# Four-block hybrid sequence model over 1024 prompt and 32 decode tokens

A Trainium2 kernel in raw Bass, and a series of changes to it. Each change is traced through the code, then its result is given.

The kernel carries 1056 tokens, in three tiles of 352, through four residual blocks: a convolution, recurrence and spatial-gating mixer, a gated convolution mixer, and an MLP after each. A plan of units drives PE. Matmul operands are split into high and low parts by ScalarE, VectorE and GpSimd, and unit results rotate through six PSUM banks, while banks `M0` and `M1` serve norms, gates, transposes and spatial steps. Every engine has its own block of code, PE, ScalarE and VectorE walk the same unit numbers, and counting semaphores such as `evac_d`, `x_new` and `o_pe` order them. In the last block the residual is finished in nine pieces of up to 128 tokens; PE transposes each piece with `out_rows`, ScalarE and VectorE copy it out of PSUM, and DMA stores it.

## The inputs

The reference program's inputs, by name, type and shape:

~~~text
x_prompt: float32 [1, 1024, 1024]
x_sample: float32 [1, 32, 1024]
cache_b_conv: float32 [1, 1, 3, 512]
state_b_h: float32 [1, 1, 512]
cache_c_conv: float32 [1, 1, 2, 1024]
norm_mix_pre: float32 [2, 1024]
norm_mix_post: float32 [2, 1024]
norm_ffn_pre: float32 [2, 1024]
norm_ffn_post: float32 [2, 1024]
w_in_even: float32 [1, 1024, 2048]
a_v_gain: float32 [1, 512]
a_w_s: float32 [1, 4, 128, 128]
a_b_s: float32 [1, 4, 128]
b_conv_w: float32 [1, 4, 512]
b_conv_b: float32 [1, 512]
b_wa: float32 [1, 8, 64, 64]
b_ba: float32 [1, 512]
b_wx: float32 [1, 8, 64, 64]
b_bx: float32 [1, 512]
b_lambda: float32 [1, 512]
w_out_even: float32 [1, 1024, 1024]
c_w_in: float32 [1, 1024, 3072]
c_conv_w: float32 [1, 3, 1024]
c_w_out: float32 [1, 1024, 1024]
mlp_up: float32 [2, 1024, 4096]
mlp_down: float32 [2, 4096, 1024]
~~~

## The kernel

This version passes the check below. Parts that the changes do not touch are left out, as marked.

~~~python
from collections import namedtuple
from contextlib import ExitStack
import concourse.bass as bass
from concourse import mybir
P = 128
D = 1024
SEQ = 1024
DEC = 32
TOK = SEQ + DEC
NT = 3
TT = TOK // NT
KC = D // P
FF = 4096
GROUPS = FF // D
HALF = D // 2
HC = HALF // P
EPS = 1e-6
CB = 4
CC = 3
NJ = 4
JW = TT // NJ
NB = 6
M0, M1 = 6, 7
V_GAIN, V_CONV_B, V_BIAS, V_LAMBDA, V_H0 = 0, 64, 80, 92, 96
V_CONV_C, V_VALUE, V_ROWS = 100, 124, 128
V_FIRST = 16
G_MIX_PRE, G_FFN_PRE, G_MIX_POST, G_FFN_POST = 0, 2, 4, 6
PRE_GAIN = [G_MIX_PRE, G_FFN_PRE, G_MIX_PRE + 1, G_FFN_PRE + 1]
POST_GAIN = [G_MIX_POST, G_FFN_POST, G_MIX_POST + 1, G_FFN_POST + 1]
T_CONV_B, T_H, T_CONV_C, T_COLS = 0, 24, 32, 64
LB = (CB - 1) + SEQ + (CB - 1) + DEC
LV = LB - (CB - 1)
LT = LV // 3
LS = SEQ + CB - 1
PB = (CC - 1) + SEQ + (CC - 1) + DEC
PS = SEQ + CC - 1
F32 = mybir.dt.float32
F32R = mybir.dt.float32r
ALU = mybir.AluOpType
ACT = mybir.ActivationFunctionType
Unit = namedtuple("Unit", "load t src kind m")
Load = namedtuple("Load", "name row col slot free first")
EVEN_COLS = [8, 9, 10, 11, 4, 5, 6, 7, 12, 13, 14, 15, 0, 1, 2, 3]
EVEN_KINDS = ["xb"] * 4 + ["v"] * 4 + ["gb"] * 4 + ["u"] * 4
ROTATING = ("p0", "p1", "p2")
# ... lines 46 to 48 left out
    def oldest():
        return min(ROTATING, key=lambda s: -1 if freed[s] is None else freed[s])
    def load(name, row, col, slot, free):
        loads.append([name, row, col, slot, free, None])
        return len(loads) - 1
# ... lines 54 to 85 left out
    def entry():
        b = len(units) - 12
        return [("ha", b + 3), ("hb", b + 7), (None, None), (None, None)]
# ... lines 89 to 127 left out
def build(nc, A, O):
    UNITS, LOADS, START, OUT = plan()
    N_UNITS, N_LOADS = len(UNITS), len(LOADS)
    BLOCK = [o + 12 for o in OUT]
# ... lines 132 to 139 left out
    SCALAR_OUT = ("eo", "oo")
# ... lines 141 to 150 left out
    with ExitStack() as ctx:
# ... lines 152 to 160 left out
        def sem(name):
            return ctx.enter_context(nc.semaphore(name))
        CH = KC * TOK
# ... lines 164 to 234 left out
        def chunk_buf(bufs, c):
            return bufs[(0 if c < 2 else 2) + c % 2]
        def tiles3(buf):
            return buf[:, :].rearrange("p (k n) -> p k n", k=KC)
        def pt(buf, c, t):
            return buf[:, c * TOK + t * TT:c * TOK + t * TT + TT]
        def part(buf, k0, k1, t, c0=0, c1=TT):
            return tiles3(buf)[:, k0:k1, t * TT + c0:t * TT + c1]
        def rstd_wide(t, n, c0=0, c1=TT):
            return rstd[:, t * TT + c0:t * TT + c1].unsqueeze(1).to_broadcast([P, n, c1 - c0])
        def vec(i, rows=P):
            return vecs[0:rows, i:i + 1]
        def gain(g, k):
            return vec(V_GAIN + g * KC + k)
# ... lines 249 to 265 left out
        W = [w_views(l.slot, i) for i, l in enumerate(LOADS)]
# ... lines 267 to 271 left out
        SLOTS = ROTATING + ("s", "x", "ha", "hb")
        fill = [sum(LOADS[j].slot == l.slot for j in range(i)) for i, l in enumerate(LOADS)]
        x_save = [nc.dram_tensor(f"x_save{u}", [P, CH], F32, kind="Internal").ap() for u in range(4)]
        ps = ctx.enter_context(nc.psum_tensor("ps", [P, 8, 512], F32))
        def bank(n):
            return ps[:, n % NB, 0:TT]
# ... lines 278 to 366 left out
        def wait(eng, s, n):
            if n > 0:
                eng.wait_ge(s, n)
        NORM = {}
        for b in range(4):
            for i, (what, t) in enumerate([("post", 0), ("post", 1), ("pre", 0), ("post", 2), ("pre", 1), ("pre", 2)]
                                          if b < 3 else [("post", 0), ("post", 1), ("post", 2)]):
                NORM[b, what, t] = 6 * b + i
        COLS_STEP = {("post", 0): (4, 5), ("post", 1): (8, 6), ("pre", 0): (10, 6), ("post", 2): (13, 3),
                     ("pre", 1): (16, 2), ("pre", 2): (20, 4)}
        SPREAD_STEP = {("post", 0): (5, 3), ("post", 1): (9, 5), ("pre", 0): (13, 1), ("post", 2): (14, 4),
                       ("pre", 1): (17, 5), ("pre", 2): (21, 6)}
        COL_AT, SPREAD_AT = {}, {}
        for b, what, t in NORM:
            if (b, what, t) != (3, "post", 2):
                COL_AT[BLOCK[b] + COLS_STEP[what, t][0], COLS_STEP[what, t][1]] = (b, what, t)
                SPREAD_AT[BLOCK[b] + SPREAD_STEP[what, t][0], SPREAD_STEP[what, t][1]] = (b, what, t)
        OUT_LAST = [b + 4 * t + 3 for b in BLOCK for t in range(NT)] + [b - 1 for b in BLOCK]
        FIRST_TWO = [s + i for s in START[1:] for i in range(2)]
        EARLY_LOW = [UNITS[s].load + i for s in START[1:] for i in (2, 3)]
        GATE_STEPS = (((10, 5), (11, 0), (11, 3), (11, 6), (12, 1), (12, 4)),
                      ((16, 1), (16, 4), (16, 7), (17, 2), (17, 4), (17, 7)),
                      ((22, 1), (22, 4), (22, 7), (23, 2), (23, 4), (23, 7)),
                      ((29, 1), (29, 4), (29, 7), (30, 2), (30, 4), (30, 7)))
        CONV_AT = (8, 10, 14, 21)
        DECAY_AT = (12, 17, 23, 30)
        SCAN_AT = (13, 18, 24, 31)
        SPATIAL_FIRST = 30
        SPATIAL_BANK = [M1, M1] + [M0, M1] * 5
        GATE_AT = {at: (j, i) for j, steps in enumerate(GATE_STEPS) for i, at in enumerate(steps)}
        VALUE_AT = {(16 + 3 * c + (i + 1) // 2, (5, 1, 5)[i]): (c, i) for c in range(HC) for i in range(3)}
        SPATIAL_AT = {(SPATIAL_FIRST + i, 3): i for i in range(3 * HC)}
        SMALL_AT = set(GATE_AT) | set(VALUE_AT)
        MIX = [4, 5, 6, 7, 0, 1, 2, 3]
        TMP_NO = {n: i for i, n in enumerate(n for n, u in enumerate(UNITS) if u.kind in ("k2", "k0"))}
        UNIT_OF = {(u.kind, u.m, u.t): n for n, u in enumerate(UNITS) if u.kind in ("k1", "k2", "k0")}
        def out_piece(i):
            t, s = i // 3, i % 3
            n = P if s < 2 else TT - 2 * P
            rows = part(x_old, 0, KC, t, s * P, s * P + P) if s < 2 else tiles3(x_hi_raw)[:, :, t * P:t * P + P]
            return t, s * P, n, rows
        block = ctx.enter_context(nc.Block())
        @block.sync
        def _(sp):
            def source(l):
                name, i = LOADS[l].name
                w = A[name][i]
                return w[LOADS[l].row:LOADS[l].row + D, LOADS[l].col * P:LOADS[l].col * P + P]
# ... lines 415 to 424 left out
            def save(u, t):
                sp.dma_start(part(x_save[u], 0, KC, t), part(f, 0, KC, t)).then_inc(x_saved, 16)
            xp = A["x_prompt"][0].rearrange("(n p) d -> p n d", p=P)
            for n in range(SEQ // P):
# ... lines 429 to 448 left out
            for l in range(4, N_LOADS):
                for b in range(3):
                    i = entry[b + 1]
                    if l in (i + 1, i + 4, i + 5):
                        t = (i + 1, i + 4, i + 5).index(l)
                        sp.wait_ge(x_new, 6 * b + 2 * t + 2)
                        save(b + 1, t)
                load(l)
# ... lines 457 to 468 left out
                if LOADS[l].slot == "x" and LOADS[l].col == 3:
                    b = START.index(max(s for s in START if s <= LOADS[l].free))
                    sp.wait_ge(x_saved, 48 * (b + 1))
                    for t in range(NT):
                        sp.dma_start(part(x_old, 0, KC, t), part(x_save[b], 0, KC, t)).then_inc(x_back[t], 16)
            yp = O["y_prompt"][0].rearrange("n (k c) -> n k c", c=P)
            ys = O["y_sample"][0].rearrange("n (k c) -> n k c", c=P)
# ... lines 476 to 489 left out
        def _(pool):
            nc.gpsimd.memset(ident[:, :], 0.0).then_inc(consts, 1)
            pool.wait_ge(consts, 1)
            nc.gpsimd.affine_select(out=ident[:, :], in_=ident[:, :], compare_op=ALU.not_equal, fill=1.0, base=0,
                                    pattern=[[-1, P]], channel_multiplier=1).then_inc(consts, 1)
            nc.gpsimd.memset(ones[:, :], 1.0).then_inc(consts, 1)
            nc.gpsimd.memset(eps[:, :], EPS).then_inc(consts, 1)
            nc.gpsimd.memset(xb_pad[:, :, 0:CB - 1], 0.0).then_inc(zeros, 1)
            r = V_FIRST
            for name, n in VEC_SRC:
                flat = A[name][0] if name in ("state_b_h", "b_conv_w", "c_conv_w") else A[name]
                pool.dma_start(vec_rows[r:r + n, :], flat.rearrange("r (c p) -> (r c) p", p=P)).then_inc(v_in2, 16)
                r += n
            r = 0
            for name, n in VEC_CACHES:
                pool.dma_start(cache_rows[r:r + n, :], A[name][0, 0].rearrange("r (c p) -> (r c) p", p=P)
                               ).then_inc(v_in2, 16)
                r += n
            pool.wait_ge(x0_t, 8)
            pool.wait_ge(row_ss, 8)
            nc.gpsimd.memset(gate_w[:, :, :, :], 0.0).then_inc(zeros, 1)
            pool.wait_ge(ws_ok, 1)
            nc.gpsimd.memset(ws_t[64:P, :, 0:64], 0.0).then_inc(ws_masked, 1)
            pool.wait_ge(ws_masked, 1)
            pool.wait_ge(pe_unit, START[2])
            for c in range(2):
                nc.gpsimd.memset(cp[c][:, 0:CC - 1], 0.0).then_inc(czeros, 1)
            for n in TMP_NO:
                u = UNITS[n]
                c, t = u.m, u.t
                if u.kind == "k2":
                    if (c, t) == (2, 0):
                        pool.wait_ge(x_saved, 48 * 3)
                        pool.wait_ge(x_ready, 24 * 3)
                        for i in (2, 3):
                            nc.gpsimd.memset(cp[i][:, 0:CC - 1], 0.0).then_inc(czeros, 1)
                    if c >= 4 and t == 0:
                        pool.wait_ge(cconv, 6 * (c - 1))
                        pool.wait_ge(ctails, 2 * (c - 1))
                    pool.wait_ge(evac_d, evac_no[UNIT_OF["k1", c, t]] + 1)
                    pool.wait_ge(evac_d, evac_no[n] + 1)
                    for (o0, w, tok, smp) in tile_pieces(t):
                        dst = (PS + CC - 1) if smp else (CC - 1 + tok)
                        ins = nc.gpsimd.tensor_tensor(chunk_buf(cp, c)[:, dst:dst + w], tmp[n % 3][:, o0:o0 + w],
                                                      chunk_buf(cg, c)[:, tok:tok + w], ALU.mult)
                    ins.then_inc(y_mul, 1)
                else:
                    y = chunk_buf(cy, c)[:, t * TT:(t + 1) * TT]
                    pool.wait_ge(cconv, 6 * c + 6)
                    pool.wait_ge(evac_d, evac_no[n] + 1)
                    nc.gpsimd.tensor_tensor(y, tmp[n % 3][:, :], y, ALU.mult).then_inc(y_mul, 1)
                    pool.wait_ge(y_mul, TMP_NO[n] + 1)
                    pool.wait_ge(y_high, 3 * c + t + 1)
                    nc.gpsimd.tensor_tensor(pt(h_lo, c, t), y, pt(h_hi, c, t).bitcast(F32),
                                            ALU.subtract).then_inc(y_ready, 1)
        @block.tensor
        def _(pe):
            EVEN_ORDER = (4, 5, 6, 7, 0, 1, 2, 3)
            IN_ORDER = tuple(range(KC))
            def unit(n):
                u = UNITS[n]
                X = u.src == "X"
# ... lines 552 to 607 left out
            def col_sums(b, what, t):
                n = NORM[b, what, t]
                if what == "post":
                    pe.wait_ge(f_acc, 24 * b + 12 + 4 * (t + 1))
                else:
                    pe.wait_ge(x_acc, 3 * b + t + 1)
                wait(pe, rooted, n)
                for j in range(NJ):
                    c0 = t * TT + j * JW
                    last = nc.tensor.matmul(ps[0:JW, M0, j:j + 1], sq_sum[:, c0:c0 + JW], ones[:, 0:1],
                                            start=True, stop=True)
                last.then_inc(col, 1)
            def spread(b, what, t):
                n = NORM[b, what, t]
                pe.wait_ge(inverted, n + 1)
                wait(pe, rs_ready, n)
                for j in range(NJ):
                    last = nc.tensor.transpose(ps[:, M1, j * JW:(j + 1) * JW],
                                               rcol[0:JW, j:j + 1].to_broadcast([JW, P]), ident[0:JW, 0:JW])
                last.then_inc(bc, 1)
# ... lines 628 to 645 left out
            def gate(j, n):
# ... lines 647 to 654 left out
                nc.tensor.matmul(ps[:, M0, 0:LT], gate_w[:, g, j, :], xc[j % 2][:, t * LT:(t + 1) * LT],
                                 start=True, stop=True).then_inc(gate_pe, 1)
            def values_to_rows(c, part_no):
                if part_no == 0:
# ... lines 659 to 661 left out
                if part_no < 2:
                    for n in range(4):
                        m = 4 * part_no + n
                        last = nc.tensor.transpose(ps[:, M1, n * P:(n + 1) * P], gelu[c % 2][:, m * P:(m + 1) * P],
                                                   ident[:, :])
                else:
                    last = nc.tensor.transpose(ps[0:DEC, M1, 0:P], gelu[c % 2][:, SEQ:TOK], ident[:, :])
                last.then_inc(vt_pe, 1)
            def spatial(n):
# ... lines 671 to 675 left out
                if n == 2:
                    pe.wait_ge(gate_act, 24)
                wait(pe, sgu_ok, n if n < 2 else n - 1)
                if part_no < 2:
                    for i in range(4):
                        last = nc.tensor.matmul(ps[:, a, i * P:(i + 1) * P],
                                                v_tok[:, 4 * part_no + i, h * P:(h + 1) * P], ws_t[:, h, :],
                                                start=True, stop=True)
                else:
                    last = nc.tensor.matmul(ps[:, a, 0:DEC], v_tok_s[:, h * P:(h + 1) * P], ws_t[0:DEC, h, 0:DEC],
                                            start=True, stop=True)
                last.then_inc(sgu_pe, 1)
            def keep_warm(a):
                for i in range(2):
                    nc.tensor.matmul(ps[:, a, 0:P], ident[:, :], ones[:, :], start=True, stop=True)
            def out_rows(i, a):
                t, c0, n, rows = out_piece(i)
                pe.wait_ge(x_new, 18 + i + 1)
                for k in range(KC):
                    if (i, k) == (8, 4):
                        pe.wait_ge(x_new, 18 + 10)
                    c = k * TOK + t * TT + c0
                    last = nc.tensor.transpose(ps[0:n, a + k // 4, (k % 4) * P:(k % 4 + 1) * P], f[:, c:c + n],
                                               ident[:, :])
                last.then_inc(o_pe, 1)
            X_BLOCK_AT = {(0, 3): (3, M0), (0, 7): (4, 4), (1, 4): (5, M0), (2, 0): (6, 4), (2, 5): (7, M0)}
            def between(n, i):
                if n < START[1]:
                    if (n, i) in X_BLOCK_AT:
                        m, a = X_BLOCK_AT[n, i]
                        if m == 3:
                            pe.wait_ge(c_ok, 1)
                        if m == 4:
# ... lines 709 to 721 left out
                    if (n, i) == (4, 3):
# ... lines 723 to 725 left out
                        nc.tensor.transpose(ps[:, M1, P:P + CACHE_ROWS], cache_rows[:, :],
                                            ident[0:CACHE_ROWS, 0:CACHE_ROWS]).then_inc(c_t, 1)
                    if (n, i) == (3, 7):
                        pe.wait_ge(x0_a, 7)
# ... lines 730 to 754 left out
                if (n, i) == (START[3] + 30, 3):
                    pe.wait_ge(tails, 4 * HC)
                    pe.wait_ge(ctails, 2 * KC)
                    nc.tensor.transpose(ps[0:T_COLS, M0, 0:P], tail[:, :], ident[:, :]).then_inc(t_pe, 1)
                if (n, i) == (BLOCK[3] + 10, 2):
                    pe.wait_ge(rs_ready, NORM[3, "post", 1] + 1)
                    out_rows(0, M0)
                if (n, i) == (BLOCK[3] + 10, 6):
# ... lines 763 to 765 left out
            for i in range(2):
                nc.tensor.matmul(ps[:, 5, 0:TT], tmp[0][:, 0:P], tmp[0][:, :], start=True, stop=True)
            pe.wait_ge(consts, 4)
            x_block(0, 0)
            x_block(1, 2)
            pe.wait_ge(v_in, 16)
            nc.tensor.transpose(ps[:, M1, 0:V_FIRST], vec_rows[0:V_FIRST, :], ident[0:V_FIRST, 0:V_FIRST]
                                ).then_inc(c_t, 1)
            x_block(2, 4)
            for n in range(N_UNITS):
                unit(n)
            B = BLOCK[3]
            pe.wait_ge(evac_d, evac_no[B + 7] + 1)
            out_rows(2, 0)
            pe.wait_ge(o_a, 2)
            col_sums(3, "post", 2)
            spread(3, "post", 2)
            pe.wait_ge(evac_d, evac_no[B + 9] + 1)
            out_rows(3, 2)
            pe.wait_ge(evac_d, evac_no[B + 11] + 1)
            out_rows(4, 4)
            pe.wait_ge(rs_ready, NORM[3, "post", 2] + 1)
            out_rows(5, M0)
            for i, a in LAST_ROWS:
                pe.wait_ge(o_a, i - 3)
                keep_warm(a)
                out_rows(i, a)
        @block.scalar
        def _(act):
            def high(l):
                act.wait_ge(w_in[LOADS[l].slot], (32 if LOADS[l].slot in ("ha", "hb") else 16) * (fill[l] + 1))
                nc.scalar.copy(W[l][0], W[l][2]).then_inc(w_high, 1)
            def rs_root(b, what, t):
                n = NORM[b, what, t]
                act.wait_ge(col, n + 1)
                wait(act, inverted, n)
                nc.scalar.activation(root[0:JW, :], ps[0:JW, M0, 0:NJ], ACT.Sqrt, bias=eps[0:JW, 0:1],
                                     scale=1.0 / D).then_inc(rooted, 1)
            def rs_copy(b, what, t):
                act.wait_ge(bc, NORM[b, what, t] + 1)
                nc.scalar.copy(rstd[:, t * TT:(t + 1) * TT], ps[:, M1, 0:TT]).then_inc(rs_ready, 1)
            def x_squares(u, t):
                for h in range(2):
                    act.wait_ge(x_new, 6 * (u - 1) + 2 * t + h + 1)
                    nc.scalar.activation(part(x_old, 4 * h, 4 * h + 4, t), part(f, 4 * h, 4 * h + 4, t),
                                         ACT.Square).then_inc(x_sq, 1)
            def x_part(u, t, k0, k1):
                for k in range(k0, k1):
                    if u > 0:
                        act.wait_ge(x_new, 6 * (u - 1) + 2 * t + k // 4 + 1)
                    nc.scalar.activation(pt(x_hi, k, t), pt(f, k, t), ACT.Identity,
                                         scale=gain(PRE_GAIN[u], k)).then_inc(x_high, 1)
# ... lines 818 to 841 left out
            def up_unit(n):
# ... lines 843 to 846 left out
                nc.scalar.copy(pt(h_hi, u.m, u.t), tmp[n % 3][:, :]).then_inc(h_high, 1)
            def gather(i, a):
                t, c0, w, rows = out_piece(i)
                act.wait_ge(o_pe, i + 1)
                nc.scalar.copy(rows[0:w], ps[0:w, a:a + 2, :].rearrange("p b (k n) -> p (b k) n", k=4)
                               ).then_inc(o_a, 1)
# ... lines 853 to 918 left out
            def rows_copy(n):
                act.wait_ge(row_bc, n + 1)
                c0, w, a = ((0, 512, M0), (512, 512, M1), (SEQ, DEC, M0))[n]
                nc.scalar.copy(rstd[:, c0:c0 + w], ps[:, a, 0:w]).then_inc(row_ok, 1)
            row_squares(0)
            x_half(0)
            x_half(1)
            act.wait_ge(c_t, 1)
            nc.scalar.copy(vecs[:, 0:V_FIRST], ps[:, M1, 0:V_FIRST]).then_inc(c_ok, 1)
            x_half(2)
            act.wait_ge(w_in[LOADS[0].slot], 16)
# ... lines 930 to 953 left out
            act.wait_ge(c_t, 2)
            nc.scalar.copy(vecs[:, V_FIRST:V_ROWS], ps[:, M1, V_FIRST:V_ROWS]).then_inc(c_ok, 1)
            nc.scalar.copy(caches[:, :], ps[:, M1, P:P + CACHE_ROWS]).then_inc(c_ok, 1)
            row_squares(6)
            rows_copy(0)
# ... lines 959 to 988 left out
            def decays(j):
                act.wait_ge(gate_act, 6 * j + 6)
                if j == 0:
                    act.wait_ge(soft_ok, SOFT_STEPS)
                else:
                    act.wait_ge(scanned, 2 * j)
                nc.scalar.activation(rc[:, :], q[:, :], ACT.Exp, scale=soft[:, 8, j:j + 1]).then_inc(lru_act, 1)
                act.wait_ge(lru_act, 3 * j + 1)
                nc.scalar.activation(q[:, :], q[:, :], ACT.Tanh, scale=soft[:, 7, j:j + 1]).then_inc(lru_act, 1)
            def drive_root(j):
                act.wait_ge(lru_act, 3 * j + 2)
                act.wait_ge(lru_dve, 4 * j + 2)
                nc.scalar.activation(q[:, :], q[:, :], ACT.Sqrt, scale=4.0).then_inc(lru_act, 1)
            def last_state(j):
                act.wait_ge(scanned, 2 * j + 2)
                nc.scalar.copy(tail[:, T_H + j:T_H + j + 1], mixed[:, HC + j, SEQ - 1:SEQ]).then_inc(tails, 1)
                nc.scalar.copy(tail[:, T_H + HC + j:T_H + HC + j + 1], mixed[:, HC + j, TOK - 1:TOK]).then_inc(tails, 1)
            def value_half(c, h):
                act.wait_ge(vt_pe, 3 * c + h + 1)
                if h < 2:
                    nc.scalar.copy(v_tok[:, 4 * h:4 * h + 4, c * P:(c + 1) * P],
                                   ps[:, M1, :].rearrange("p (n j) -> p n j", n=4)).then_inc(vt_ok, 1)
                else:
                    if c == 0:
                        act.wait_ge(row_ss, 9)
                    nc.scalar.copy(v_tok_s[:, c * P:(c + 1) * P], ps[0:DEC, M1, 0:P]).then_inc(vt_ok, 1)
            def value_roots():
                act.wait_ge(vt_ok, 12)
                for n in range(8):
                    wait(act, v_ss, n)
                    nc.scalar.activation(v_junk[:, :], v_tok[:, n, :], ACT.Square,
                                         accum_out=row_sq[:, n:n + 1]).then_inc(v_ss, 1)
                act.wait_ge(v_ss, 8)
                nc.scalar.activation(v_junk[0:DEC, :], v_tok_s[:, :], ACT.Square,
                                     accum_out=row_sq[0:DEC, 8:9]).then_inc(v_ss, 1)
                act.wait_ge(v_ss, 9)
                nc.scalar.activation(row_root[:, 0:8], row_sq[:, 0:8], ACT.Sqrt, bias=eps[:, 0:1],
                                     scale=1.0 / HALF).then_inc(v_rt, 1)
                nc.scalar.activation(row_root[0:DEC, 8:9], row_sq[0:DEC, 8:9], ACT.Sqrt, bias=eps[0:DEC, 0:1],
                                     scale=1.0 / HALF).then_inc(v_rt, 1)
            def gelu_panel(c, n):
                act.wait_ge(evac_d, evac_no[n] + 1)
                g = gelu[c % 2]
                if c < 11:
                    nc.scalar.activation(g[:, :], g[:, :], ACT.Gelu_apprx_tanh).then_inc(gelued, 1)
                else:
                    t = UNITS[n].t
                    nc.scalar.activation(g[:, t * TT:(t + 1) * TT], g[:, t * TT:(t + 1) * TT],
                                         ACT.Gelu_apprx_tanh).then_inc(gelued, 1)
            def mix_part(i, t):
                act.wait_ge(mix_mul, 3 * i + t + 1)
                if i < HC:
                    act.wait_ge(conv, 4 * min(i + 2, HC))
                else:
                    act.wait_ge(sgu_pe, 3 * HC)
                ch = MIX[i]
                nc.scalar.copy(pt(h_hi, ch, t), mixed[:, ch, t * TT:(t + 1) * TT]).then_inc(mix_high, 1)
            def mix_parts(i):
                for t in range(NT):
                    mix_part(i, t)
            GELU_AT = {14: 0, 17: 1, 20: 2, 23: 3, 26: 4, 30: 5, 32: 6, 35: 7, 38: 8, 41: 9, 44: 10}
            MIX_AT = {30: 0, 33: 1, 35: 2, 37: 3, 43: 4, 44: 5, 46: 6}
            def even_unit(n):
                if n == 9:
                    act.wait_ge(ws_pe, 1)
                    nc.scalar.copy(ws_t[:, :, :].rearrange("p h j -> p (h j)"), ps[:, M1, :]).then_inc(ws_ok, 1)
                for at in sorted(at for at in SMALL_AT if at[0] == n):
                    if at in GATE_AT:
                        gate(*GATE_AT[at])
                    if at in VALUE_AT:
                        value_half(*VALUE_AT[at])
                for j in range(HC):
                    if n == DECAY_AT[j]:
                        decays(j)
                if n == 26:
                    value_roots()
                if n in GELU_AT:
                    c = GELU_AT[n]
                    gelu_panel(c, 14 + 3 * c)
                if 45 <= n:
                    gelu_panel(11, n)
                for j in range(HC):
                    if n == DECAY_AT[j] + 1:
                        drive_root(j)
                    if n == SCAN_AT[j] + 4:
                        last_state(j)
                if n == 14:
                    for j in range(HC):
                        conv_rows(j)
                if n in MIX_AT:
                    mix_parts(MIX_AT[n])
                if n > 45:
                    mix_part(7, n - 46)
# ... lines 1082 to 1102 left out
            for n in range(N_UNITS):
# ... lines 1104 to 1109 left out
                if kind == "up":
                    up_unit(n)
                if kind in ("k1", "k2", "k0"):
                    odd_unit(n)
                if kind in ("eo", "oo", "dn3"):
                    out_unit(n)
                turn_after(n)
                if n == START[3] + 30:
                    act.wait_ge(t_pe, 1)
                    nc.scalar.copy(tail_rows[:, :], ps[0:T_COLS, M0, 0:P]).then_inc(t_ok, 1)
                if n == BLOCK[3] + 10:
                    gather(1, M0)
                for l in range(4, N_LOADS):
                    if high_at[l - 4] == n:
                        high(l)
            gather(2, 0)
            rs_root(3, "post", 2)
            rs_copy(3, "post", 2)
            gather(3, 2)
            gather(4, 4)
            gather(5, M0)
            for i, a in LAST_ROWS:
                t, c0, w, rows = out_piece(i)
                act.wait_ge(o_pe, i + 1)
                nc.scalar.copy(rows[0:w, 4:8, :], ps[0:w, a + 1, :].rearrange("p (k n) -> p k n", k=4)
                               ).then_inc(o_a, 1)
        @block.vector
        def _(dve):
            steps = [0]
            def link(ins):
                ins.then_inc(soft_ok, 1)
                steps[0] += 1
                dve.wait_ge(soft_ok, steps[0])
            def softplus():
                dve.wait_ge(soft_act, 2)
                e, z, z2, poly = soft[:, 1, :], soft[:, 2, :], soft[:, 3, :], soft[:, 4, :]
                link(nc.vector.tensor_scalar(soft[:, 0, :], e, 2.0, None, ALU.add))
                link(nc.vector.reciprocal(soft[:, 5, :], soft[:, 0, :]))
                link(nc.vector.tensor_tensor(z, e, soft[:, 5, :], ALU.mult))
                link(nc.vector.tensor_tensor(z2, z, z, ALU.mult))
                link(nc.vector.tensor_scalar(poly, z2, 1.0 / 15, 1.0 / 13, ALU.mult, ALU.add))
                for odd in (11, 9, 7, 5, 3, 1):
                    link(nc.vector.tensor_tensor(poly, poly, z2, ALU.mult))
# ... lines 1153 to 1160 left out
            def low(l):
                dve.wait_ge(w_high, l + 1)
                hi, lo, raw = W[l]
                nc.vector.tensor_tensor(lo, raw, hi.bitcast(F32), ALU.subtract).then_inc(w_ready, 1)
            def rs_inverse(b, what, t):
                n = NORM[b, what, t]
                dve.wait_ge(rooted, n + 1)
                wait(dve, bc, n)
                nc.vector.reciprocal(rcol[0:JW, :], root[0:JW, :]).then_inc(inverted, 1)
            def f_scale(b, t):
                dve.wait_ge(rs_ready, NORM[b, "post", t] + 1)
                if UNITS[BLOCK[b]].kind == "dn3":
                    dve.wait_ge(f_gained, (24 if b == 1 else 48) - 12 + 4 * (t + 1))
                else:
                    dve.wait_ge(evac_a, evac_no[BLOCK[b] + 4 * t + 3] + 1)
                if b < 3:
                    for h in range(2):
                        c = part(f, 4 * h, 4 * h + 4, t)
                        nc.vector.tensor_tensor(c, c, rstd_wide(t, 4), ALU.mult).then_inc(f_scaled, 1)
                else:
                    for s in range(3):
                        f_scale_last(3 * t + s)
            def f_scale_last(i):
                t, c0, n, rows = out_piece(i)
                c = part(f, 0, KC, t, c0, c0 + n)
                nc.vector.tensor_tensor(c, c, rstd_wide(t, KC, c0, c0 + n), ALU.mult).then_inc(f_scaled, 1)
            def x_add(b, t):
                dve.wait_ge(x_back[t], 16 * (b + 1))
                if b < 3:
                    for h in range(2):
                        dve.wait_ge(f_scaled, 6 * b + 2 * t + h + 1)
                        c = part(f, 4 * h, 4 * h + 4, t)
                        nc.vector.tensor_tensor(c, c, part(x_old, 4 * h, 4 * h + 4, t), ALU.add).then_inc(x_new, 1)
                else:
                    for s in range(3 if t == 0 else 2):
                        x_add_last(3 * t + s)
            def x_add_last(i, k0=0, k1=KC):
                t, c0, n, rows = out_piece(i)
                dve.wait_ge(x_back[t], 64)
                dve.wait_ge(f_scaled, 18 + i + 1)
                c = part(f, k0, k1, t, c0, c0 + n)
                nc.vector.tensor_tensor(c, c, part(x_old, k0, k1, t, c0, c0 + n), ALU.add).then_inc(x_new, 1)
            def x_sum(u, t):
                dve.wait_ge(x_sq, 6 * (u - 1) + 2 * t + 2)
                n = 6 * (u - 1) + 2 * t
                for i, h in enumerate((4, 2)):
                    c = part(x_old, 0, h, t)
                    nc.vector.tensor_tensor(c, c, part(x_old, h, 2 * h, t), ALU.add).then_inc(x_tree, 1)
                    dve.wait_ge(x_tree, n + i + 1)
                nc.vector.tensor_tensor(sq_sum[:, t * TT:(t + 1) * TT], pt(x_old, 0, t), pt(x_old, 1, t), ALU.add
                                        ).then_inc(x_acc, 1)
            def x_low(u, t, k0, k1):
                if u > 0:
                    dve.wait_ge(x_acc, 3 * (u - 1) + t + 1)
                for k in range(k0, k1):
                    dve.wait_ge(x_high, 24 * u + 8 * t + k + 1)
                    nc.vector.scalar_tensor_tensor(pt(x_lo, k, t), pt(f, k, t), gain(PRE_GAIN[u], k),
                                                   pt(x_hi, k, t).bitcast(F32), ALU.mult, ALU.subtract
                                                   ).then_inc(x_ready, 1)
            def out_sum(n):
# ... lines 1221 to 1229 left out
                else:
                    wait(dve, f_acc, i)
                    nc.vector.tensor_tensor(dst, dst, tmp[n % 3][:, :], ALU.add).then_inc(f_acc, 1)
            def h_low(n):
                u = UNITS[n]
# ... lines 1235 to 1293 left out
            def x_half(n):
                dve.wait_ge(x0_t, n + 1)
                nc.vector.tensor_copy(tiles3(f)[:, 0:4, n * P:(n + 1) * P],
                                      ps[:, X_BANK[n], :].rearrange("p (k n) -> p k n", k=4)).then_inc(x0_a, 1)
# ... lines 1298 to 1320 left out
            def convolve(j):
                if j == 0:
                    dve.wait_ge(pad_in, 1)
                    dve.wait_ge(x_saved, 48)
                    dve.wait_ge(c_ok, 2)
                if j == 1:
                    dve.wait_ge(x0_t, 9)
                    dve.wait_ge(row_ss, 9)
                if j > 1:
                    dve.wait_ge(lru_mul, 3 * (j - 2) + 1)
                    dve.wait_ge(gate_pe, 6 * (j - 2) + 6)
                c = xc[j % 2]
                dve.wait_ge(evac_d, evac_no[8 + j] + 1)
                nc.vector.tensor_scalar(c[:, :], xb_pad[:, j, 0:LV], vec(V_CONV_B + j), vec(V_BIAS + j),
                                        ALU.mult, ALU.add).then_inc(conv, 1)
                for r in range(1, CB):
                    dve.wait_ge(conv, 4 * j + r)
                    nc.vector.scalar_tensor_tensor(c[:, :], xb_pad[:, j, r:r + LV], vec(V_CONV_B + r * HC + j),
                                                   c[:, :], ALU.mult, ALU.add).then_inc(conv, 1)
            def decay(j):
                dve.wait_ge(gate_act, 6 * j + 3)
                nc.vector.tensor_tensor(ig[j % 2][:, :], ig[j % 2][:, :], xc[j % 2][:, :], ALU.mult).then_inc(lru_mul, 1)
                dve.wait_ge(lru_act, 3 * j + 1)
                nc.vector.tensor_scalar(rc[:, :], rc[:, :], 0.5, 0.5, ALU.mult, ALU.add).then_inc(lru_dve, 1)
                dve.wait_ge(lru_dve, 4 * j + 1)
                dve.wait_ge(lru_act, 3 * j + 2)
                nc.vector.scalar_tensor_tensor(lru_t[:, :], q[:, :], 1.0, rc[:, :], ALU.add, ALU.mult
                                               ).then_inc(lru_dve, 1)
                dve.wait_ge(lru_dve, 4 * j + 2)
                nc.vector.scalar_tensor_tensor(lru_t[:, :], lru_t[:, :], 2.0, rc[:, :], ALU.subtract, ALU.mult,
                                               reverse0=True).then_inc(lru_dve, 1)
                dve.wait_ge(lru_dve, 4 * j + 3)
                nc.vector.tensor_scalar(rc[:, :], lru_t[:, :], 2.0, -1.0, ALU.mult, ALU.add).then_inc(lru_dve, 1)
                dve.wait_ge(lru_mul, 3 * j + 1)
                nc.vector.tensor_tensor(ig[j % 2][:, :], ig[j % 2][:, :], lru_t[:, :], ALU.mult).then_inc(lru_mul, 1)
            def scan(j):
# ... lines 1357 to 1361 left out
                nc.vector.tensor_tensor_scan(mixed[:, HC + j, 0:SEQ], rc[:, 0:SEQ], q[:, 0:SEQ], 0.0, ALU.mult,
                                             ALU.add).then_inc(scanned, 1)
                nc.vector.tensor_tensor_scan(mixed[:, HC + j, SEQ:TOK], rc[:, LS:LS + DEC], q[:, LS:LS + DEC],
                                             vec(V_H0 + j), ALU.mult, ALU.add).then_inc(scanned, 1)
            def value_norm():
                dve.wait_ge(v_rt, 2)
                dve.wait_ge(s_in, 32)
                nc.vector.reciprocal(row_rstd[:, 0:8], row_root[:, 0:8]).then_inc(v_inv, 1)
                nc.vector.reciprocal(row_rstd[0:DEC, 8:9], row_root[0:DEC, 8:9]).then_inc(v_inv, 1)
                dve.wait_ge(v_inv, 2)
                for n in range(9):
                    rows = P if n < 8 else DEC
                    v = v_tok[:, n, :] if n < 8 else v_tok_s[:, :]
                    nc.vector.tensor_scalar(v, v, row_rstd[0:rows, n:n + 1], None, ALU.mult).then_inc(v_ok, 1)
                dve.wait_ge(v_ok, 9)
                nc.vector.tensor_tensor(v_out_s[:, :], v_tok_s[:, :], v_gain_bc[0:DEC, :], ALU.mult).then_inc(v_done, 1)
            def spatial_bias(n):
# ... lines 1379 to 1385 left out
                if part_no < 2:
                    nc.vector.scalar_tensor_tensor(
                        mixed[:, h, part_no * 512:(part_no + 1) * 512].rearrange("p (n i) -> p n i", n=4),
                        ps[:, a, :].rearrange("p (n i) -> p n i", n=4), vec(V_VALUE + h),
                        bias_bc[:, h:h + 1, :].to_broadcast([P, 4, P]), ALU.mult, ALU.add).then_inc(sgu_ok, 1)
                else:
                    nc.vector.scalar_tensor_tensor(mixed[:, h, SEQ:TOK], ps[:, a, 0:DEC], vec(V_VALUE + h),
                                                   bias_bc[:, h, 0:DEC], ALU.mult, ALU.add).then_inc(sgu_ok, 1)
            def mix(i, t):
                ch, g = MIX[i], (i + 4) % 2
# ... lines 1396 to 1410 left out
            MUL_AT = {28: 0, 32: 1, 34: 2, 36: 3, 39: 4, 42: 5, 45: 6}
            MIX_LOW_AT = {32: 0, 35: 1, 37: 2, 39: 3, 44: 4, 45: 5, 47: 6}
            def even_unit(n):
                if n == 1:
                    row_inverse(1)
                    row_inverse(2)
                if n == 3:
                    x_low(0, 2, 0, 8)
                if n == 5:
                    softplus()
                for j in range(HC):
                    if n == SCAN_AT[j]:
                        scan(j)
                    if n == DECAY_AT[j]:
                        decay(j)
                    if n == CONV_AT[j]:
                        convolve(j)
                if n == 27:
                    value_norm()
                if n in MUL_AT:
                    for t in range(NT):
                        mix(MUL_AT[n], t)
                if n in MIX_LOW_AT:
                    for t in range(NT):
                        mix_low(MIX_LOW_AT[n], t)
                if n > 45:
                    mix(7, n - 46)
                if n == 47:
                    mix_low(7, 0)
            def odd_convolve(c):
# ... lines 1441 to 1505 left out
            for n in range(N_UNITS):
# ... lines 1507 to 1516 left out
                if kind in SCALAR_OUT:
                    out_sum(n)
                if kind == "dn3" and n - 1 not in OUT_LAST and UNITS[n - 1].kind == "dn3":
                    out_sum(n - 1)
                if kind == "dn3" and n in OUT_LAST:
                    out_sum(n)
                if UNITS[n - 1].kind == "up" and n - 1 not in FIRST_TWO:
                    h_low(n - 1)
                for l in range(4, N_LOADS):
                    if low_at[l - 4] == n < OUT[0]:
                        low(l)
                if n < OUT[0]:
                    even_unit(n)
                turn_after(n)
                if n == START[2] + 11:
                    odd_convolve(0)
                if n == START[2] + 13:
                    odd_convolve(1)
                if kind == "k0" and UNITS[n].t == 0 and UNITS[n].m >= 2:
                    odd_convolve(UNITS[n].m)
                for l in range(4, N_LOADS):
                    if low_at[l - 4] == n >= OUT[0] and l not in EARLY_LOW:
                        low(l)
            x_add_last(5)
            rs_inverse(3, "post", 2)
            dve.wait_ge(rs_ready, NORM[3, "post", 2] + 1)
            dve.wait_ge(f_gained, 48)
            for i in (6, 7):
                f_scale_last(i)
                x_add_last(i)
            f_scale_last(8)
            x_add_last(8, 0, 4)
            x_add_last(8, 4, 8)
            for i, a in LAST_ROWS:
                t, c0, w, rows = out_piece(i)
                dve.wait_ge(o_pe, i + 1)
                nc.vector.tensor_copy(rows[0:w, 0:4, :], ps[0:w, a, :].rearrange("p (k n) -> p k n", k=4)
                                      ).then_inc(o_d, 1)
VEC_SRC = [("norm_ffn_pre", 2 * KC), ("norm_mix_post", 2 * KC), ("norm_ffn_post", 2 * KC), ("b_conv_w", CB * HC), ("b_conv_b", HC), ("b_ba", HC), ("b_bx", HC), ("b_lambda", HC), ("state_b_h", HC),
            ("c_conv_w", CC * KC), ("a_v_gain", HC)]
VEC_CACHES = [("cache_b_conv", (CB - 1) * HC), ("cache_c_conv", (CC - 1) * KC)]
N_VEC2 = len(VEC_SRC) + len(VEC_CACHES)
CACHE_ROWS = (CB - 1) * HC + (CC - 1) * KC
SOFT_STEPS = 5 + 12 + 5
LAST_ROWS = ((6, 0), (7, 2), (8, 4))
X_BANK = (0, 2, 4, M0, 4, M0, 4, M0)
_INS = ['x_prompt', 'x_sample', 'cache_b_conv', 'state_b_h', 'cache_c_conv', 'norm_mix_pre', 'norm_mix_post',
        'norm_ffn_pre', 'norm_ffn_post', 'w_in_even', 'a_v_gain', 'a_w_s', 'a_b_s', 'b_conv_w', 'b_conv_b', 'b_wa',
        'b_ba', 'b_wx', 'b_bx', 'b_lambda', 'w_out_even', 'c_w_in', 'c_conv_w', 'c_w_out', 'mlp_up', 'mlp_down']
_OUTS = [("y_prompt", (1, SEQ, D)), ("y_sample", (1, DEC, D)), ("v", (1, 1, DEC, HALF)),
         ("bconv_p", (1, 1, CB - 1, HALF)), ("bh_p", (1, 1, HALF)), ("cconv_p", (1, 1, CC - 1, D)),
         ("bconv_s", (1, 1, CB - 1, HALF)), ("bh_s", (1, 1, HALF)), ("cconv_s", (1, 1, CC - 1, D))]
def kernel(**inputs):
# ... lines 1570 to 1575 left out
    for name in _INS:
        a = _np.ascontiguousarray(inputs[name])
        arrays[f"in_{name}_dram"] = a
        ins[name] = nc.dram_tensor(f"in_{name}_dram", a.shape, _mybir.dt.from_np(a.dtype), kind="ExternalInput").ap()
    for name, shape in _OUTS:
        outs[name] = nc.dram_tensor(f"out_{name}_dram", shape, _mybir.dt.float32, kind="ExternalOutput").ap()
# ... lines 1582 to 1585 left out
~~~

## The check

Each version is built for the chip and then run in the instruction-level simulator with its race detector on. The run must end, and the outputs must be finite and agree with the reference within bounds. A version can fail by a data race (a PSUM bank conflict among them), a semaphore race, a deadlock, NaN or inf, wrong values, a read of memory that it has not written, or a refusal by the build. The simulator fills memory that was never written with NaN and refuses most reads of bytes that still belong to an earlier tile.

## Change 1, to the kernel above

~~~diff
--- before.py
+++ after.py
@@ -391,7 +391,7 @@
         CONV_AT = (8, 10, 14, 21)
         DECAY_AT = (12, 17, 23, 30)
         SCAN_AT = (13, 18, 24, 31)
-        SPATIAL_FIRST = 30
+        SPATIAL_FIRST = 31
         SPATIAL_BANK = [M1, M1] + [M0, M1] * 5
         GATE_AT = {at: (j, i) for j, steps in enumerate(GATE_STEPS) for i, at in enumerate(steps)}
         VALUE_AT = {(16 + 3 * c + (i + 1) // 2, (5, 1, 5)[i]): (c, i) for c in range(HC) for i in range(3)}
@@ -685,15 +685,10 @@
                     last = nc.tensor.matmul(ps[:, a, 0:DEC], v_tok_s[:, h * P:(h + 1) * P], ws_t[0:DEC, h, 0:DEC],
                                             start=True, stop=True)
                 last.then_inc(sgu_pe, 1)
-            def keep_warm(a):
-                for i in range(2):
-                    nc.tensor.matmul(ps[:, a, 0:P], ident[:, :], ones[:, :], start=True, stop=True)
             def out_rows(i, a):
                 t, c0, n, rows = out_piece(i)
                 pe.wait_ge(x_new, 18 + i + 1)
                 for k in range(KC):
-                    if (i, k) == (8, 4):
-                        pe.wait_ge(x_new, 18 + 10)
                     c = k * TOK + t * TT + c0
                     last = nc.tensor.transpose(ps[0:n, a + k // 4, (k % 4) * P:(k % 4 + 1) * P], f[:, c:c + n],
                                                ident[:, :])
@@ -779,16 +774,15 @@
             out_rows(2, 0)
             pe.wait_ge(o_a, 2)
             col_sums(3, "post", 2)
-            spread(3, "post", 2)
             pe.wait_ge(evac_d, evac_no[B + 9] + 1)
             out_rows(3, 2)
+            spread(3, "post", 2)
             pe.wait_ge(evac_d, evac_no[B + 11] + 1)
             out_rows(4, 4)
             pe.wait_ge(rs_ready, NORM[3, "post", 2] + 1)
             out_rows(5, M0)
             for i, a in LAST_ROWS:
                 pe.wait_ge(o_a, i - 3)
-                keep_warm(a)
                 out_rows(i, a)
         @block.scalar
         def _(act):
@@ -1046,7 +1040,6 @@
             def mix_parts(i):
                 for t in range(NT):
                     mix_part(i, t)
-            GELU_AT = {14: 0, 17: 1, 20: 2, 23: 3, 26: 4, 30: 5, 32: 6, 35: 7, 38: 8, 41: 9, 44: 10}
             MIX_AT = {30: 0, 33: 1, 35: 2, 37: 3, 43: 4, 44: 5, 46: 6}
             def even_unit(n):
                 if n == 9:
@@ -1060,11 +1053,10 @@
                 for j in range(HC):
                     if n == DECAY_AT[j]:
                         decays(j)
-                if n == 26:
+                if n == 27:
                     value_roots()
-                if n in GELU_AT:
-                    c = GELU_AT[n]
-                    gelu_panel(c, 14 + 3 * c)
+                if 12 <= n < 45 and n % 3 == 2:
+                    gelu_panel((n - 12) // 3, n)
                 if 45 <= n:
                     gelu_panel(11, n)
                 for j in range(HC):
@@ -1124,8 +1116,8 @@
                         high(l)
             gather(2, 0)
             rs_root(3, "post", 2)
+            gather(3, 2)
             rs_copy(3, "post", 2)
-            gather(3, 2)
             gather(4, 4)
             gather(5, M0)
             for i, a in LAST_ROWS:
@@ -1192,14 +1184,14 @@
                         c = part(f, 4 * h, 4 * h + 4, t)
                         nc.vector.tensor_tensor(c, c, part(x_old, 4 * h, 4 * h + 4, t), ALU.add).then_inc(x_new, 1)
                 else:
-                    for s in range(3 if t == 0 else 2):
+                    for s in range(3):
                         x_add_last(3 * t + s)
-            def x_add_last(i, k0=0, k1=KC):
+            def x_add_last(i):
                 t, c0, n, rows = out_piece(i)
                 dve.wait_ge(x_back[t], 64)
                 dve.wait_ge(f_scaled, 18 + i + 1)
-                c = part(f, k0, k1, t, c0, c0 + n)
-                nc.vector.tensor_tensor(c, c, part(x_old, k0, k1, t, c0, c0 + n), ALU.add).then_inc(x_new, 1)
+                c = part(f, 0, KC, t, c0, c0 + n)
+                nc.vector.tensor_tensor(c, c, part(x_old, 0, KC, t, c0, c0 + n), ALU.add).then_inc(x_new, 1)
             def x_sum(u, t):
                 dve.wait_ge(x_sq, 6 * (u - 1) + 2 * t + 2)
                 n = 6 * (u - 1) + 2 * t
@@ -1425,7 +1417,7 @@
                         decay(j)
                     if n == CONV_AT[j]:
                         convolve(j)
-                if n == 27:
+                if n == 28:
                     value_norm()
                 if n in MUL_AT:
                     for t in range(NT):
@@ -1537,16 +1529,12 @@
                 for l in range(4, N_LOADS):
                     if low_at[l - 4] == n >= OUT[0] and l not in EARLY_LOW:
                         low(l)
-            x_add_last(5)
             rs_inverse(3, "post", 2)
             dve.wait_ge(rs_ready, NORM[3, "post", 2] + 1)
             dve.wait_ge(f_gained, 48)
-            for i in (6, 7):
+            for i, a in LAST_ROWS:
                 f_scale_last(i)
                 x_add_last(i)
-            f_scale_last(8)
-            x_add_last(8, 0, 4)
-            x_add_last(8, 4, 8)
             for i, a in LAST_ROWS:
                 t, c0, w, rows = out_piece(i)
                 dve.wait_ge(o_pe, i + 1)
~~~

The change moves the spatial, `value_roots` and `value_norm` steps and one `gelu_panel` step, drops `keep_warm`, reorders `spread` and `rs_copy` in the tail, and makes `x_add_last` one whole-piece addition. Two things are to be checked: whether every `x_new` threshold in `out_rows` is reached after its piece of `f` is final, and whether the tail orders of `spread`, `out_rows`, `gather` and `rs_copy` form no circular wait.

`x_add` increments `x_new` twice per tile in blocks 0 to 2, so it stands at 3 × 6 = 18 before the last block. There `for s in range(3):` runs pieces 0 to 2 and 3 to 5, and the tail loop over `LAST_ROWS` runs 6, 7 and 8. Each `x_add_last(i)` is one addition over all `KC` chunks, behind `dve.wait_ge(f_scaled, 18 + i + 1)`. VectorE's queue is strict FIFO, as the PSUM page of the Trainium skill states. Piece i therefore brings `x_new` to 18 + i + 1, the value `out_rows` waits for; piece 8 gives 27, and nothing asks for more.

In the tail PE runs `col_sums`, `out_rows(3, 2)`, `spread`; ScalarE runs `rs_root`, `gather(3, 2)`, `rs_copy`; VectorE runs `rs_inverse` after pieces 3 to 5. `rs_root` needs `col`, `rs_inverse` needs `rooted`, and `out_rows(3, 2)` needs `x_new` at 22, issued before `rs_inverse`. `gather(3, 2)` needs `o_pe` at 4, `spread` needs `inverted`, and `rs_copy` needs `bc`. Every wait points at an instruction that nothing behind it holds up, so no circle forms. The moved mixer steps run forward as well: the last `VALUE_AT` entry is (26, 5), `value_roots` runs at unit 27, `value_norm` at 28, and the first spatial step is (31, 3).

Verdict: it passes the check.

Result: the version passed the check.

## Change 2, to the kernel above

~~~diff
--- before.py
+++ after.py
@@ -1046,7 +1046,6 @@
             def mix_parts(i):
                 for t in range(NT):
                     mix_part(i, t)
-            GELU_AT = {14: 0, 17: 1, 20: 2, 23: 3, 26: 4, 30: 5, 32: 6, 35: 7, 38: 8, 41: 9, 44: 10}
             MIX_AT = {30: 0, 33: 1, 35: 2, 37: 3, 43: 4, 44: 5, 46: 6}
             def even_unit(n):
                 if n == 9:
@@ -1060,11 +1059,10 @@
                 for j in range(HC):
                     if n == DECAY_AT[j]:
                         decays(j)
-                if n == 26:
+                if n == 27:
                     value_roots()
-                if n in GELU_AT:
-                    c = GELU_AT[n]
-                    gelu_panel(c, 14 + 3 * c)
+                if 12 <= n < 45 and n % 3 == 2:
+                    gelu_panel((n - 12) // 3, n)
                 if 45 <= n:
                     gelu_panel(11, n)
                 for j in range(HC):
~~~

The change replaces the `GELU_AT` table with a rule running each `gelu_panel` at its own unit, and moves `value_roots` from unit 26 to 27. Two things are to be checked: whether `value_norm` at unit 27 can get `v_rt` without `value_roots` depending on later VectorE work, and whether each `gelu` panel is fully evacuated before its activation and activated before `mix` reads it.

`value_norm` opens with `dve.wait_ge(v_rt, 2)`, and both increments come from the end of `value_roots`. That function starts with `act.wait_ge(vt_ok, 12)`. `VALUE_AT` holds twelve entries, four values of c times three parts, at units 16 to 26, so all twelve `value_half` calls precede unit 27 on ScalarE. Its other waits are on `v_ss`, which ScalarE raises itself. Unit 27 has no gate, value or decay step in front, and `gelu_panel(4, 26)` before it waits for the evacuation of unit 26. So `v_rt` needs no VectorE work behind `value_norm`.

`12 <= n < 45 and n % 3 == 2` selects 14, 17, up to 44, and `(n - 12) // 3` gives c = 0 to 10, so n = 14 + 3c throughout. Each call waits for `evac_no[n] + 1` at the panel's third unit. Only panel 5 moves, from unit 30 to 29. `gelued` still rises in panel order, its sixth increment marking panel 5, and `MUL_AT` reads that panel at unit 32. Both places hold.

Verdict: it passes the check.

Result: the version passed the check.

## Change 3, on top of change 1

~~~diff
--- before.py
+++ after.py
@@ -1040,6 +1040,7 @@
             def mix_parts(i):
                 for t in range(NT):
                     mix_part(i, t)
+            GELU_AT = {14: 0, 17: 1, 20: 2, 23: 3, 26: 4, 30: 5, 32: 6, 35: 7, 38: 8, 41: 9, 44: 10}
             MIX_AT = {30: 0, 33: 1, 35: 2, 37: 3, 43: 4, 44: 5, 46: 6}
             def even_unit(n):
                 if n == 9:
@@ -1053,10 +1054,11 @@
                 for j in range(HC):
                     if n == DECAY_AT[j]:
                         decays(j)
-                if n == 27:
+                if n == 26:
                     value_roots()
-                if 12 <= n < 45 and n % 3 == 2:
-                    gelu_panel((n - 12) // 3, n)
+                if n in GELU_AT:
+                    c = GELU_AT[n]
+                    gelu_panel(c, 14 + 3 * c)
                 if 45 <= n:
                     gelu_panel(11, n)
                 for j in range(HC):
~~~

The change brings back the `GELU_AT` table, with panel 5 at unit 30, and moves `value_roots` from unit 27 to 26. Two things are to be checked: whether all twelve `vt_ok` increments precede `value_roots` in ScalarE's order at unit 26, and whether panel 5 in `gelu[1]` is activated before `mix` reads it and before that buffer is refilled.

`VALUE_AT` has its last three entries at (25, 5), (26, 1) and (26, 5); the other nine lie at units 16 to 23. In ScalarE's `even_unit(26)` the loop over `sorted(at for at in SMALL_AT if at[0] == n)` runs the two `value_half` calls of that unit, and `if n == 26:` comes below it. Each call adds one to `vt_ok`, so all twelve are issued before `act.wait_ge(vt_ok, 12)`, and the wait is met by work in front of it.

Panel 5 covers units 27 to 29 and lies in `gelu[5 % 2]`, which is `gelu[1]`. At unit 30 `gelu_panel(5, 29)` waits for the evacuation of unit 29. The `decays(3)` in front of it needs `gate_act` at 24, the unit's own gates, and `scanned` at 6, VectorE's third scan at unit 24. The panel is thus activated without later VectorE work. It gives the sixth `gelued` increment, ahead of panel 6 at unit 32, and `mix(1, t)` follows at unit 32. The next panel in `gelu[1]` is 7, units 33 to 35, after that read in VectorE's order. Both places hold.

Verdict: it passes the check.

Result: the version passed the check.

## Change 4, to the kernel above

~~~diff
--- before.py
+++ after.py
@@ -1537,16 +1537,12 @@
                 for l in range(4, N_LOADS):
                     if low_at[l - 4] == n >= OUT[0] and l not in EARLY_LOW:
                         low(l)
-            x_add_last(5)
             rs_inverse(3, "post", 2)
             dve.wait_ge(rs_ready, NORM[3, "post", 2] + 1)
             dve.wait_ge(f_gained, 48)
-            for i in (6, 7):
+            for i, a in LAST_ROWS:
                 f_scale_last(i)
                 x_add_last(i)
-            f_scale_last(8)
-            x_add_last(8, 0, 4)
-            x_add_last(8, 4, 8)
             for i, a in LAST_ROWS:
                 t, c0, w, rows = out_piece(i)
                 dve.wait_ge(o_pe, i + 1)
~~~

The change removes the separate `x_add_last(5)` call from VectorE's tail and handles pieces 6 to 8 in one loop with whole-piece additions. Two things are to be checked: whether `f_scale_last` and `x_add_last` in the loop stay ordered through `f_scaled`, and whether piece 5 is still added and `x_new` still reaches every value that `out_rows` waits for.

`f_scale_last(i)` gives the increment of `f_scaled` numbered 18 + i + 1: pieces 0 to 5 come from `f_scale`, and the loop issues 6, 7 and 8. Each `x_add_last(i)` behind it waits for exactly 18 + i + 1, so scaling and addition stay ordered.

`x_add` still has `for s in range(3 if t == 0 else 2):`, so it adds pieces 0 to 2 and then 3 and 4. Nothing adds piece 5 now. The increments of `x_new` are 18 from blocks 0 to 2, five from `x_add` and three from the loop, 26 in all. `out_rows(5, M0)` waits for 24, which piece 6 supplies; `out_rows(6, 0)` passes at 25 and `out_rows(7, 2)` at 26. `out_rows(8, 4)` waits for 18 + 8 + 1 = 27.

VectorE has gone on to its copies, where i = 8 waits for `o_pe` at 9, as ScalarE does. Eight pieces are transposed, and the ninth increment lies behind PE's wait for 27. No engine can move. Piece 5 also leaves without `x_old`, but values are compared only after a run ends, and this one stops first.

Verdict: it deadlocks.

Result: the version deadlocked.

~~~text
DeadlockException: Deadlock detected!
simulate(): machine quiescent with 23 timeline(s) still parked — deadlock:
  Core 0: PE is stuck at I-15967 (Matmult, kernel.py:698): x_new (Sem154) is 26 and must be >= 27. Everything found on this core th
~~~

## Change 5, on top of change 2

~~~diff
--- before.py
+++ after.py
@@ -391,7 +391,7 @@
         CONV_AT = (8, 10, 14, 21)
         DECAY_AT = (12, 17, 23, 30)
         SCAN_AT = (13, 18, 24, 31)
-        SPATIAL_FIRST = 30
+        SPATIAL_FIRST = 31
         SPATIAL_BANK = [M1, M1] + [M0, M1] * 5
         GATE_AT = {at: (j, i) for j, steps in enumerate(GATE_STEPS) for i, at in enumerate(steps)}
         VALUE_AT = {(16 + 3 * c + (i + 1) // 2, (5, 1, 5)[i]): (c, i) for c in range(HC) for i in range(3)}
@@ -1196,8 +1196,8 @@
                 t, c0, n, rows = out_piece(i)
                 dve.wait_ge(x_back[t], 64)
                 dve.wait_ge(f_scaled, 18 + i + 1)
-                c = part(f, k0, k1, t, c0, c0 + n)
-                nc.vector.tensor_tensor(c, c, part(x_old, k0, k1, t, c0, c0 + n), ALU.add).then_inc(x_new, 1)
+                c = part(f, 0, KC, t, c0, c0 + n)
+                nc.vector.tensor_tensor(c, c, part(x_old, 0, KC, t, c0, c0 + n), ALU.add).then_inc(x_new, 1)
             def x_sum(u, t):
                 dve.wait_ge(x_sq, 6 * (u - 1) + 2 * t + 2)
                 n = 6 * (u - 1) + 2 * t
@@ -1423,7 +1423,7 @@
                         decay(j)
                     if n == CONV_AT[j]:
                         convolve(j)
-                if n == 27:
+                if n == 28:
                     value_norm()
                 if n in MUL_AT:
                     for t in range(NT):
~~~

The change starts the spatial steps at unit 31, moves `value_norm` to unit 28, and makes `x_add_last` address all `KC` chunks whatever `k0` and `k1` are. Two things are to be checked: whether each element of `f` in piece 8 receives `x_old` exactly once across the calls of `x_add_last`, and whether `v_tok` is normalised before `spatial` reads it.

VectorE's tail calls `x_add_last(8, 0, 4)` and then `x_add_last(8, 4, 8)`. The body now takes `c = part(f, 0, KC, t, c0, c0 + n)` and ignores `k0` and `k1`, so each call reads and writes all eight chunks of piece 8, 96 tokens wide. Both wait for `x_back[t]` at 64 and `f_scaled` at 27, already met by the time the first has started. The second call waits for nothing the first one raises. It reads `f` elements that the first may still be writing, and the Trainium skill's VectorE page says the pipeline flush does not make a same-engine read-after-write safe. Each element also receives `x_old` twice; the missing order is met first, because values are compared only at the end.

`value_roots` at unit 27 gives `v_rt`, `value_norm` at unit 28 issues the nine scalings of `v_tok` and `v_tok_s` with their `v_ok` increments, and `spatial` starts at (31, 3). That chain runs forward and holds.

What remains is the read of `f` in the second addition, unordered against the write by the first: a data race.

Verdict: it fails with a data race.

Result: the version failed with a data race.

~~~text
RaceCondition: Single-core race (core 0)
READ(f_53) without proper synchronization with prior op WRITE(f_53) which is DVE instruction #1385, but this READ is only synchronized with DVE instructions through #1384.
Prior Instruction I-22127 : DVE TensorTensor wait:S[f_scaled]>=27 out=[dt.float32@f_53_set+960:[[8448, 128], [1056, 8], [1, 96]]] in=[dt.float32@f_53_set+960:[[8448, 128], [1056, 8], [1, 96]], dt.float32@x_old_75_set+960:[[8448, 128], [1056, 8], [1, 96]]] op=AluOpType.add  update:S[x_new]++1
Current Instruction I-22130 : DVE TensorTensor wait:S[f_scaled]>=27 out=[dt.float32@f_53_set+960:[[8448, 128], [1056, 8], [1, 96]]] in=[dt.float32@f_53_set+960:[[8448, 128], [1056, 8], [1, 96]], dt.float32@x_old_75_set+960:[[8448, 128], [1056, 8], [1, 96]]] op=AluOpType.add  update:S[x_new]++1
~~~
